# A change to a kernel

A Trainium2 kernel in Tile. Each change is traced through the code before it is run; then its result is given, and at the end why.

## The inputs

From the reference program:

~~~python
D_MODEL = 1024
BATCH = 1
SEQ = 512
DEPTH = 1
CTX_LEN = 256
GRID_W = 64
NORM_EPS = 1e-6
A_GROUPS = 8
A_WIDTH = 1024
A_GW = A_WIDTH // A_GROUPS
A_CHUNK = 128
B_HEADS = 8
B_HEAD_DIM = 128
B_WIDTH = B_HEADS * B_HEAD_DIM
B_CHUNK = 64
SHORT_CONV = 3
D_FF = 2816
FFN_CONV = 3
OFF_K = 0
OFF_V = OFF_K + B_WIDTH
OFF_BA = OFF_V + B_WIDTH
OFF_Q = OFF_BA + 4 * B_HEADS
OFF_Z = OFF_Q + B_WIDTH
OFF_U = OFF_Z + B_WIDTH
OFF_AV = OFF_U + A_WIDTH
OFF_GA = OFF_AV + A_WIDTH
OFF_GB = OFF_GA + D_MODEL
IN_COLS = OFF_GB + D_MODEL
STATE_COLS = OFF_Q
kernel_name = 'hybrid_gmlp_gdn_dit_block'
_first_inputs = setup_inputs
_narrow_inputs = setup_inputs
~~~

The reference program's inputs, by name, type and shape:

~~~text
x: float32 [1, 512, 1024]
c: float32 [1, 1024]
ctx: float32 [1, 256, 1024]
c_ctx: float32 [1024]
w_mod: float32 [1, 1024, 6144]
b_mod: float32 [1, 6144]
norm1_g: float32 [1, 1024]
w_in: float32 [1, 1024, 8224]
conv_qkv: float32 [1, 3, 3072]
a_log: float32 [1, 2, 8]
dt_bias: float32 [1, 2, 8]
onorm_g: float32 [1, 128]
w_proj_b: float32 [1, 1024, 1024]
a_ln_g: float32 [1, 1024]
a_ln_b: float32 [1, 1024]
a_ws: float32 [1, 8, 128, 128]
a_bs: float32 [1, 8, 128]
w_proj_a: float32 [1, 1024, 1024]
w_out: float32 [1, 1024, 1024]
norm2_g: float32 [1, 1024]
w_up: float32 [1, 1024, 5632]
ffn_conv_w: float32 [1, 3, 2816]
ffn_conv_b: float32 [1, 2816]
w_down: float32 [1, 2816, 1024]
final_g: float32 [1024]
~~~

## The kernel

This version passes the check below.

~~~python
from contextlib import ExitStack
import numpy as np
import concourse.bass as bass
import concourse.tile as tile
from concourse import mybir
from concourse._compat import with_exitstack
F32 = mybir.dt.float32
F32R = mybir.dt.float32r
AF = mybir.ActivationFunctionType
ALU = mybir.AluOpType
AX = mybir.AxisListType
PSUM = bass.MemoryType.PSUM
DRAM = bass.MemoryType.DRAM
P = 128
D = 1024
T = 512
TC = 256
H = 8
FF = 2816
NF = FF // P
EPS = 1e-6
V_COND = 0
V_BMOD = 16
V_N1 = 64
V_N2 = 72
V_LNG = 80
V_ON = 88
V_CQ = 89
V_FW = V_CQ + 72
V_FB = V_FW + 3 * NF
V_DTB = V_FB + NF
V_ALOG = V_DTB + 16
V_N = V_ALOG + 16
C_ID, C_LE, C_GT, C_LT, C_GE = range(5)
@with_exitstack
def block_kernel(ctx: ExitStack, tc: tile.TileContext, x, ctxin, vecs, consts, wmodA, wmodB, wk, wv, wq,
                 wba, wz, wu, wav, wga, wgb, wpa, wpb, wout, wup, wdn, aws, rows, out, dbg=None):
    nc = tc.nc
    dbg = dbg or {}
    mm = nc.tensor.matmul
    cst = ctx.enter_context(tc.tile_pool(name="cst", bufs=1))
    wp = ctx.enter_context(tc.tile_pool(name="wp", bufs=2))
    dram = ctx.enter_context(tc.tile_pool(name="dram", bufs=1, space=DRAM))
    psa = ctx.enter_context(tc.tile_pool(name="psa", bufs=3, space=PSUM))
    psp = ctx.enter_context(tc.tile_pool(name="psp", bufs=2, space=PSUM))
    pss = ctx.enter_context(tc.tile_pool(name="pss", bufs=3, space=PSUM))
    hxp = ctx.enter_context(tc.tile_pool(name="hxp", bufs=16))
    hop = ctx.enter_context(tc.tile_pool(name="hop", bufs=8))
    phase = ctx.enter_context(ExitStack())
    cur = {}
    def open_phase(name, bufs):
        cur["pool"] = phase.enter_context(tc.tile_pool(name=name, bufs=1, reuse_waits="tile"))
        cur["bufs"] = bufs
    def close_phase():
        phase.close()
    def pg(tag, name, dt=F32):
        return cur["pool"].tile([P, 512], dt, tag=tag, name=name, bufs=cur["bufs"][tag])
    def row(tag, name, dt=F32):
        return cur["pool"].tile([P, 1024], dt, tag=tag, name=name, bufs=cur["bufs"][tag])
    def hot(name, dt=F32):
        return hop.tile([P, 512], dt, tag="ho", name=name)
    def hxt(name):
        return hxp.tile([P, 512], F32R, tag="hx", name=name)
    def sm(shape, name, dt=F32):
        return cst.tile(shape, dt, tag=name, name=name)
    def acc(name):
        return psa.tile([P, 512], F32, tag="acc", name=name)
    def chb(name):
        return psp.tile([P, 512], F32, tag="pp", name=name)
    def scb(name):
        return pss.tile([P, 512], F32, tag="ps", name=name)
    def dump(name, ap):
        if name in dbg:
            nc.sync.dma_start(dbg[name], ap)
    vec = sm([P, V_N], "vec")
    nc.sync.dma_start(vec, vecs)
    cons = sm([P, 5, P], "cons")
    nc.sync.dma_start(cons, consts.rearrange("m p c -> p m c"))
    ident = cons[:, C_ID]
    ones = sm([P, P], "ones")
    nc.gpsimd.memset(ones, 1.0)
    trir = sm([P, 3, P], "trir", F32R)
    nc.vector.tensor_copy(trir, cons[:, C_GT:C_GE + 1])
    GTr, LTr, GEr = trir[:, 0], trir[:, 1], trir[:, 2]
    epsb = sm([P, 1], "epsb")
    nc.gpsimd.memset(epsb, EPS)
    condr = vec[:, V_COND:V_COND + 16]
    cond = sm([P, 8, 2], "cond")
    nc.scalar.activation(cond.rearrange("p a b -> p (a b)"), condr, AF.Silu)
    def split(dst_hi, dst_lo, src):
        nc.scalar.copy(dst_hi, src)
        nc.vector.tensor_tensor(dst_lo, src, dst_hi.bitcast(F32), op=ALU.subtract)
    def wload(src, n=1024, name="w"):
        raw = wp.tile([P, 1024], F32, tag="raw", name=f"{name}r", bufs=2)
        nc.sync.dma_start(raw[:, :n], src)
        hi = wp.tile([P, 1024], F32R, tag="hi", name=f"{name}h", bufs=2)
        lo = wp.tile([P, 1024], F32R, tag="lo", name=f"{name}l", bufs=2)
        split(hi[:, :n], lo[:, :n], raw[:, :n])
        return hi, lo
    def mm3(ps, lh, ll, rh, rl, start, stop):
        mm(ps, lhsT=lh, rhs=rh, start=start, stop=False)
        mm(ps, lhsT=lh, rhs=rl, start=False, stop=False)
        mm(ps, lhsT=ll, rhs=rh, start=False, stop=stop)
    def dense_cm(ps, w, act, m=P):
        wh, wl = w
        for k in range(8):
            mm3(ps, wh[:, k * m:(k + 1) * m], wl[:, k * m:(k + 1) * m], act(0, k), act(1, k), k == 0, k == 7)
    def dense_cm2(ps, w, act):
        wh, wl = w
        for i in range(2):
            cs = slice(i * 256, i * 256 + 256)
            for k in range(8):
                mm3(ps[:, cs], wh[:, k * P:(k + 1) * P], wl[:, k * P:(k + 1) * P], act(0, k)[:, cs], act(1, k)[:, cs], k == 0, k == 7)
    def dense_tm(pss_, ws, act, tt):
        for k0 in range(2):
            wh, wl = ws[k0]
            for ps, t in zip(pss_, tt):
                for j in range(4):
                    k = 4 * k0 + j
                    s = slice(j * 256, j * 256 + 256)
                    a, b = act(0, k)[:, t * P:(t + 1) * P], act(1, k)[:, t * P:(t + 1) * P]
                    mm(ps[:, :256], lhsT=a, rhs=wh[:, s], start=k == 0, stop=False)
                    mm(ps[:, :256], lhsT=a, rhs=wl[:, s], start=False, stop=False)
                    mm(ps[:, :256], lhsT=b, rhs=wh[:, s], start=False, stop=k == 7)
    open_phase("pa", {"u": 8, "va": 4, "m": 16, "junk": 1, "mod": 5, "macc": 2, "t": 3, "ga": 2, "wst": 2, "rw": 1, "e": 2, "u2": 2})
    AB = sm([P, 8, 4], "AB")
    def ab_tile(t, c, sh, sc):
        A, B = AB[:, t, c:c + 1], AB[:, t, 2 + c:3 + c]
        nc.vector.tensor_scalar(A, sc, vec[:, V_BMOD + 8 + t:V_BMOD + 9 + t], 1.0, op0=ALU.add, op1=ALU.add)
        nc.vector.tensor_scalar(A, A, vec[:, V_N1 + t:V_N1 + t + 1], None, op0=ALU.mult)
        nc.vector.tensor_scalar(B, sh, vec[:, V_BMOD + t:V_BMOD + t + 1], None, op0=ALU.add)
    def mod_load(q, s):
        tl = []
        for i in range(4):
            raw = row("mod", f"wm{q}{s}{i}")
            nc.sync.dma_start(raw.rearrange("p (k c) -> p k c", k=2), wmodA[i * 256:(i + 1) * 256, s * D + q * 512:s * D + q * 512 + 512].rearrange("(k p) c -> p k c", p=P))
            tl += [raw[:, :512], raw[:, 512:]]
        return tl
    def mod_pe(tls):
        mr = row("junk", "modr")
        for s in range(2):
            ps = chb(f"mod{s}")
            for k in range(8):
                mm(ps[:2], lhsT=cond[:, k], rhs=tls[s][k], start=k == 0, stop=k == 7)
            nc.scalar.copy(mr[:2, s * 512:s * 512 + 512], ps[:2])
        pt = scb("modt")
        for t in range(8):
            nc.tensor.transpose(pt[:, 2 * t:2 * t + 2], mr[:2, t * P:(t + 1) * P], ident[:2, :2])
        for t in range(4):
            for c in range(2):
                ab_tile(t, c, pt[:, 2 * t + c:2 * t + c + 1], pt[:, 8 + 2 * t + c:9 + 2 * t + c])
    def mod_dve(tls, c):
        ac_ = [pg("macc", f"macc{c}{s}") for s in range(2)]
        for k in range(8):
            for s in range(2):
                src = tls[s][k] if c == 0 else None
                if c:
                    if s == 0:
                        raw = row("mod", f"wmc{k}")
                        nc.sync.dma_start(raw.rearrange("p (s c) -> p s c", s=2), wmodA[k * P:(k + 1) * P].rearrange("p (s q c) -> p s q c", s=2, q=2)[:, :, 1])
                    src = raw[:, s * 512:s * 512 + 512]
                if k == 0:
                    nc.vector.tensor_scalar(ac_[s], src, cond[:, k, c:c + 1], None, op0=ALU.mult)
                else:
                    nc.vector.scalar_tensor_tensor(ac_[s], src, cond[:, k, c:c + 1], ac_[s], op0=ALU.mult, op1=ALU.add)
            yield
        pt = scb(f"modv{c}")
        for s in range(2):
            for t in range(4):
                mm(pt[:, 4 * s + t:4 * s + t + 1], lhsT=ac_[s][:, t * P:(t + 1) * P], rhs=ones[:, 0:1], start=True, stop=True)
        for t in range(4):
            ab_tile(4 + t, c, pt[:, t:t + 1], pt[:, 4 + t:5 + t])
    def rstd_of(ss, n, name):
        r = sm(list(ss.shape), name)
        nc.scalar.activation(r, ss, AF.Sqrt, scale=1.0 / n, bias=epsb)
        nc.vector.reciprocal(r, r)
        return r
    def normed_rows(src, nt, name, tag, jtag):
        ss = sm([P, nt], name + "ss")
        tl = []
        for t in range(nt):
            r = row(tag, f"{name}{t}")
            nc.sync.dma_start(r, src[t * P:(t + 1) * P])
            junk = row(jtag, f"{name}j{t}")
            nc.scalar.activation(junk, r, AF.Square, accum_out=ss[:, t:t + 1])
            tl.append(r)
        rs = rstd_of(ss, D, name + "rs")
        for t in range(nt):
            nc.vector.tensor_scalar(tl[t], tl[t], rs[:, t:t + 1], None, op0=ALU.mult)
        return tl
    def to_h(rows_, k, A, B, hi, lo, name, tag):
        n = len(rows_) * P
        ps = acc(name)
        for t, r in enumerate(rows_):
            nc.tensor.transpose(ps[:, t * P:(t + 1) * P], r[:, k * P:(k + 1) * P], ident)
        h = pg(tag, name + "f")
        nc.vector.tensor_scalar(h[:, :n], ps[:, :n], A, B, op0=ALU.mult, op1=ALU.add)
        nc.scalar.copy(hi, h[:, :n])
        nc.vector.tensor_tensor(lo, h[:, :n], hi.bitcast(F32), op=ALU.subtract)
    xr = normed_rows(x, 4, "x", "va", "junk")
    hx = [[], []]
    m0 = [mod_load(0, i) for i in range(2)]
    mod_pe(m0)
    m1 = [mod_load(1, i) for i in range(2)]
    for _ in mod_dve(m1, 0):
        pass
    for k in range(8):
        hi, lo = hxt(f"hxh{k}"), hxt(f"hxl{k}")
        to_h(xr, k, AB[:, k, 0:1], AB[:, k, 2:3], hi, lo, f"hx{k}", "t")
        hx[0].append(hi)
        hx[1].append(lo)
        dump(f"hx{k}", hi.bitcast(F32))
    del xr, m0, m1
    def ax(i, k):
        return hx[i][k]
    modv, gtd = [], {}
    def mod2():
        yield from mod_dve(None, 1)
        for s in range(4):
            a = row("u2", f"mac{s}")
            for k in range(8):
                raw = row("mod", f"wmb{s}{k}")
                nc.sync.dma_start(raw, wmodB[k * P:(k + 1) * P, s * D:(s + 1) * D])
                if k == 0:
                    nc.vector.tensor_scalar(a, raw, cond[:, k, 0:1], None, op0=ALU.mult)
                else:
                    nc.vector.scalar_tensor_tensor(a, raw, cond[:, k, 0:1], a, op0=ALU.mult, op1=ALU.add)
                if k < 7:
                    yield
            if s in (0, 3):
                brow = row("junk", f"brow{s}")
                nc.sync.dma_start(brow[0:1], rows[0:1, (2 + (s == 3)) * D:(3 + (s == 3)) * D])
                g = row("u2", f"gt{s}")
                for hh in range(2):
                    ps = chb(f"gtp{s}{hh}")
                    cs = slice(hh * 512, hh * 512 + 512)
                    mm(ps, lhsT=ones, rhs=a[:, cs], start=True, stop=False)
                    mm(ps, lhsT=ones[0:1, :], rhs=brow[0:1, cs], start=False, stop=True)
                    nc.scalar.copy(g[:, cs], ps)
                gtd[s] = dram.tile([P, D], F32, name=f"gtd{s}")
                nc.sync.dma_start(gtd[s], g)
            else:
                ps = chb(f"mp{s}")
                for t in range(8):
                    mm(ps[:, t:t + 1], lhsT=a[:, t * P:(t + 1) * P], rhs=ones[:, 0:1], start=True, stop=True)
                v = sm([P, 8], f"mv{s}")
                nc.vector.tensor_tensor(v, ps[:, :8], vec[:, V_BMOD + 16 + 8 * s:V_BMOD + 24 + 8 * s], op=ALU.add)
                modv.append(v)
            yield
    mod2s = mod2()
    def mod2_step(n=1):
        for _ in range(n):
            next(mod2s, None)
    va = [row("va", f"va{t}") for t in range(4)]
    vsum = sm([P, 4, 4], "vsum")
    for b in range(4):
        ws = [wload(wav[b, i]) for i in range(2)]
        avp = [(chb if t == 3 else acc)(f"av{b}{t}") for t in range(4)]
        dense_tm(avp, ws, ax, range(4))
        for t in range(4):
            ps = avp[t]
            nc.scalar.activation(va[t][:, b * 256:(b + 1) * 256], ps[:, :256], AF.Gelu_apprx_tanh, accum_out=vsum[:, t, b:b + 1])
        mod2_step(1)
    nmu = sm([P, 4], "nmu")
    nc.vector.tensor_reduce(nmu, vsum, axis=AX.X, op=ALU.add)
    nc.vector.tensor_scalar(nmu, nmu, -1.0 / D, None, op0=ALU.mult)
    vss = sm([P, 4], "vss")
    for t in range(4):
        junk = row("junk", f"vj{t}")
        nc.scalar.activation(junk, va[t], AF.Square, bias=nmu[:, t:t + 1], accum_out=vss[:, t:t + 1])
    vrs = rstd_of(vss, D, "vrs")
    for t in range(4):
        nc.vector.tensor_scalar(va[t], va[t], nmu[:, t:t + 1], vrs[:, t:t + 1], op0=ALU.add, op1=ALU.mult)
    dump("va0", va[0])
    ut = []
    for b in range(8):
        w = wload(wu[b])
        ps = acc(f"u{b}")
        dense_cm(ps, w, ax)
        u = pg("u", f"u{b}")
        nc.scalar.activation(u, ps, AF.Gelu_apprx_tanh)
        ut.append(u)
        mod2_step(1)
    dump("u0", ut[0])
    wst = [pg("wst", f"wst{i}") for i in range(2)]
    lnb = row("rw", "lnb")
    nc.sync.dma_start(lnb, rows[0:1, 0:D].broadcast_to([P, D]))
    bsr = row("junk", "bsr")
    nc.sync.dma_start(bsr[0:1], rows[0:1, D:2 * D])
    for i in range(2):
        raw = pg("t", f"aws{i}")
        nc.sync.dma_start(raw.rearrange("p (g j) -> p g j", g=4), aws[4 * i:4 * i + 4].rearrange("g i j -> i g j"))
        ps = chb(f"awt{i}")
        for g in range(4):
            nc.tensor.transpose(ps[:, g * P:(g + 1) * P], raw[:, g * P:(g + 1) * P], ident)
        nc.vector.tensor_copy(wst[i], ps)
    mh, ml = [], []
    for g in range(8):
        wg = wst[g // 4][:, (g % 4) * P:(g % 4 + 1) * P]
        pe = chb(f"E{g}")
        mm(pe[:, :P], lhsT=lnb[:, g * P:(g + 1) * P], rhs=wg, start=True, stop=False)
        mm(pe[:, :P], lhsT=ones[0:1, :], rhs=bsr[0:1, g * P:(g + 1) * P], start=False, stop=True)
        e = pg("e", f"e{g}")
        nc.vector.tensor_copy(e[:, :P], pe[:, :P])
        ps = chb(f"sp{g}")
        for n in range(4):
            mm(ps[:, n * P:(n + 1) * P], lhsT=va[n][:, g * P:(g + 1) * P], rhs=wg, start=True, stop=True)
        m = pg("t", f"m{g}")
        nc.vector.scalar_tensor_tensor(m.rearrange("p (n i) -> p n i", n=4), ps.rearrange("p (n i) -> p n i", n=4),
                                       vec[:, V_LNG + g:V_LNG + g + 1], e[:, None, :P].broadcast_to([P, 4, P]), op0=ALU.mult, op1=ALU.add)
        nc.vector.tensor_tensor(m, m, ut[g], op=ALU.mult)
        hi, lo = pg("m", f"mh{g}", F32R), pg("m", f"ml{g}", F32R)
        split(hi, lo, m)
        mh.append(hi)
        ml.append(lo)
    dump("m0", mh[0].bitcast(F32))
    del ut, va
    yad = dram.tile([8, P, T], F32, name="yad")
    def gate_a(b):
        ga = pg("ga", f"ga{b}")
        w = wload(wga[b])
        ps = acc(f"ga{b}")
        dense_cm(ps, w, ax)
        nc.scalar.activation(ga, ps, AF.Sigmoid)
        w = wload(wpa[b])
        ps = acc(f"pa{b}")
        dense_cm(ps, w, lambda i, k: (mh, ml)[i][k])
        nc.vector.tensor_tensor(ga, ps, ga, op=ALU.mult)
        nc.scalar.dma_start(yad[b], ga)
        mod2_step(4)
    for b in range(5):
        gate_a(b)
    cr = normed_rows(ctxin, 2, "c", "va", "junk")
    hch = [hot(f"hch{i}", F32R) for i in range(4)]
    hcl = [hot(f"hcl{i}", F32R) for i in range(4)]
    def ac(i, k):
        return (hch, hcl)[i][k // 2][:, (k % 2) * TC:(k % 2 + 1) * TC]
    for k in range(8):
        to_h(cr, k, AB[:, k, 1:2], AB[:, k, 3:4], ac(0, k), ac(1, k), f"hc{k}", "t")
    del cr
    nea = sm([P, 16], "nea")
    nc.scalar.activation(nea, vec[:, V_ALOG:V_ALOG + 16], AF.Exp)
    nc.vector.tensor_scalar(nea, nea, -1.0, None, op0=ALU.mult)
    wbt = wload(wba, 256, "wba")
    class Gates:
        pass
    def gates(act, nt, name):
        n = nt * 8
        G = Gates()
        G.nt = nt
        ps = acc(name + "ba")
        dense_cm(ps[:32, :nt * P], wbt, act, m=32)
        bc = pg("t", name + "bc")
        nc.scalar.copy(bc[:32, :nt * P], ps[:32, :nt * P])
        pt = chb(name + "bt")
        for t in range(nt):
            nc.tensor.transpose(pt[:, t * 32:(t + 1) * 32], bc[:32, t * P:(t + 1) * P], ident[:32, :32])
        ba = sm([P, 32, nt], name + "bat")
        nc.vector.tensor_copy(ba, pt[:, :nt * 32].rearrange("p (t c) -> p c t", c=32))
        beta = sm([P, 16, nt], name + "be")
        nc.scalar.activation(beta, ba[:, 0:16], AF.Sigmoid)
        G.beta = beta.rearrange("p (d h) t -> p d (h t)", d=2)
        g = sm([P, 16, nt], name + "g")
        q = sm([P, 16, nt], name + "q")
        y = sm([P, 16, nt], name + "y")
        nc.vector.tensor_tensor(g, ba[:, 16:32], vec[:, V_DTB:V_DTB + 16, None].broadcast_to([P, 16, nt]), op=ALU.add)
        nc.vector.scalar_tensor_tensor(q, g, -1.0, g, op0=ALU.mult, op1=ALU.min)
        nc.scalar.activation(y, q, AF.Exp)
        nc.vector.tensor_scalar(q, y, 2.0, None, op0=ALU.add)
        nc.vector.reciprocal(q, q)
        nc.vector.tensor_tensor(y, y, q, op=ALU.mult)
        nc.vector.tensor_tensor(q, y, y, op=ALU.mult)
        z = sm([P, 16, nt], name + "z")
        nc.vector.tensor_scalar(z, q, 1.0 / 19, None, op0=ALU.mult)
        for c in (17, 15, 13, 11, 9, 7, 5, 3):
            nc.vector.scalar_tensor_tensor(z, z, 1.0 / c, q, op0=ALU.add, op1=ALU.mult)
        nc.vector.scalar_tensor_tensor(z, z, 1.0, y, op0=ALU.add, op1=ALU.mult)
        nc.vector.tensor_scalar(z, z, 2.0, None, op0=ALU.mult)
        nc.vector.scalar_tensor_tensor(g, g, 0.0, z, op0=ALU.max, op1=ALU.add)
        nc.vector.tensor_tensor(g, g, nea[:, :, None].broadcast_to([P, 16, nt]), op=ALU.mult)
        gf = g.rearrange("p (d h) t -> p d (h t)", d=2)
        ghi = sm([P, 2, n], name + "gh", F32R)
        glo = sm([P, 2, n], name + "gl")
        nc.vector.tensor_copy(ghi, gf)
        nc.vector.tensor_tensor(glo, gf, ghi.bitcast(F32), op=ALU.subtract)
        G.ghi, G.glo = ghi.bitcast(F32), glo
        pe = chb(name + "ex")
        for i, (m, d) in enumerate(((C_LE, 0), (C_GE, 1), (C_GT, 0), (C_LT, 1))):
            mm(pe[:, i * n:(i + 1) * n], lhsT=cons[:, m], rhs=gf[:, d], start=True, stop=True)
        mm(pe[:, 4 * n:6 * n], lhsT=ones, rhs=gf.rearrange("p d n -> p (d n)"), start=True, stop=True)
        ex = sm([P, 6, n], name + "exs")
        nc.scalar.activation(ex.rearrange("p a n -> p (a n)"), pe[:, :6 * n], AF.Exp)
        G.egc, G.egd, G.ege = ex[:, 0:2], ex[:, 2:4], ex[:, 4:6]
        G.ssk, G.ssq = sm([P, n], name + "ssk"), sm([P, n], name + "ssq")
        G.rk = sm([P, n], name + "rk")
        G.sneg = sm([P, 2, n], name + "sneg")
        G.s = sm([P, 2, n], name + "s")
        G.coef = sm([P, n], name + "coef")
        dump(name + "g", g)
        dump(name + "be", beta)
        return G
    GX = gates(ax, 4, "x")
    GC = gates(ac, 2, "c")
    for b in range(5, 8):
        gate_a(b)
    mod2_step(99)
    B2, A2 = modv
    nc.vector.scalar_tensor_tensor(A2, A2, 1.0, vec[:, V_N2:V_N2 + 8], op0=ALU.add, op1=ALU.mult)
    del mh, ml
    close_phase()
    open_phase("pd", {"kq": 8, "v": 2, "tok": 8, "mat": 8, "yb": 2, "xv": 1, "gr": 3, "gm": 2, "cv": 2})
    def conv(ps, j, dst, n, name):
        y = pg("cv", name)
        nc.scalar.activation(y[:, :n], ps[:, :n], AF.Copy, scale=vec[:, V_CQ + 24 + j:V_CQ + 25 + j])
        nc.vector.scalar_tensor_tensor(y[:, 1:n], ps[:, :n - 1], vec[:, V_CQ + j:V_CQ + j + 1], y[:, 1:n], op0=ALU.mult, op1=ALU.add)
        nc.vector.scalar_tensor_tensor(y[:, :n - 1], ps[:, 1:n], vec[:, V_CQ + 48 + j:V_CQ + 49 + j], y[:, :n - 1], op0=ALU.mult, op1=ALU.add)
        nc.scalar.activation(dst, y[:, :n], AF.Silu)
    class Unit:
        pass
    def project(heads, act, n, with_q, name):
        per = 512 // n
        units = []
        for u0 in range(0, len(heads), per):
            U = Unit()
            U.hs = heads[u0:u0 + per]
            for nm, wsrc, off in (("k", wk, 0), ("q", wq, 16), ("v", wv, 8))[:]:
                if nm == "q" and not with_q:
                    continue
                dst = pg("v" if nm == "v" else "kq", f"{name}{nm}{u0}")
                for i, h in enumerate(U.hs):
                    w = wload(wsrc[h])
                    ps = acc(f"{name}{nm}{h}")
                    dense_cm(ps[:, :n], w, act)
                    conv(ps, off + h, dst[:, i * n:(i + 1) * n], n, f"{name}cv{h}")
                setattr(U, nm, dst)
            units.append(U)
        return units
    def sumsq(ps, dst, name):
        sq = pg("gr", name)
        for i in range(4):
            nc.scalar.activation(sq[:, i * P:(i + 1) * P], ps[:, i * P:(i + 1) * P], AF.Square, accum_out=dst[:, i:i + 1])
    def tr4(src, name):
        ps = chb(name)
        for i in range(4):
            nc.tensor.transpose(ps[:, i * P:(i + 1) * P], src[:, i * P:(i + 1) * P], ident)
        return ps
    def p3(ap, a=4):
        return ap.rearrange("p (a b) -> p a b", a=a)
    def delta_prep(units, G, with_q, name):
        nt = G.nt
        c0 = units[0].hs[0] * nt
        gs = slice(c0, c0 + 8)
        for i, U in enumerate(units):
            U.c = slice(c0 + 4 * i, c0 + 4 * i + 4)
            ps = tr4(U.k, f"{name}kt{i}")
            U.kt = pg("tok", f"{name}ktok{i}")
            nc.scalar.copy(U.kt, ps)
            sumsq(ps, G.ssk[:, U.c], f"{name}sk{i}")
            if with_q:
                ps = tr4(U.q, f"{name}qt{i}")
                sumsq(ps, G.ssq[:, U.c], f"{name}sq{i}")
        ve = nc.vector
        ve.tensor_scalar(G.rk[:, gs], G.ssk[:, gs], EPS, None, op0=ALU.add)
        ve.reciprocal(G.ssk[:, gs], G.rk[:, gs])
        nc.scalar.activation(G.rk[:, gs], G.rk[:, gs], AF.Sqrt)
        for d in range(2):
            ve.tensor_tensor(G.s[:, d, gs], G.beta[:, d, gs], G.ssk[:, gs], op=ALU.mult)
        ve.tensor_scalar(G.sneg[:, :, gs], G.s[:, :, gs], -1.0, None, op0=ALU.mult)
        ve.tensor_tensor(G.coef[:, gs], G.egc[:, 1, gs], G.s[:, 1, gs], op=ALU.mult)
        YF, YB, XB = row("mat", f"{name}YF"), row("yb", f"{name}YB"), row("mat", f"{name}XB")
        KQ = [row("mat", f"{name}KQ{d}") for d in range(2)] if with_q else None
        comp = cur["pool"].tile([P, 16, 32], F32, tag="comp", name=f"{name}comp", bufs=1)
        nc.gpsimd.memset(XB, 0.0)
        for i, U in enumerate(units):
            ps = tr4(U.v, f"{name}vt{i}")
            U.vf = pg("tok", f"{name}vf{i}")
            for s in range(4):
                sl = slice(s * P, s * P + P)
                nc.scalar.activation(U.vf[:, sl], ps[:, sl], AF.Copy, scale=G.rk[:, c0 + 4 * i + s:c0 + 4 * i + s + 1])
            del U.v
            def gamma(lhs, mask, d, nm):
                ps = chb(f"{name}{nm}{i}")
                for q, g in enumerate((G.ghi, G.glo)):
                    r = pg("gr", f"{name}{nm}r{i}{q}", F32R)
                    nc.gpsimd.tensor_tensor(p3(r), cons[:, mask:mask + 1].broadcast_to([P, 4, P]),
                                            g[:, d, U.c, None].broadcast_to([P, 4, P]), op=ALU.mult)
                    mm(ps, lhsT=lhs, rhs=r, start=q == 0, stop=q == 1)
                gm = pg("gm", f"{name}{nm}m{i}")
                nc.scalar.activation(gm, ps, AF.Exp)
                return gm
            s8 = slice(i * 512, i * 512 + 512)
            g0 = chb(f"{name}G0{i}")
            for s in range(4):
                sl = slice(s * P, s * P + P)
                mm(g0[:, sl], lhsT=U.k[:, sl], rhs=U.k[:, sl], start=True, stop=True)
            gf = gamma(GTr, C_LE, 0, "gf")
            for s in range(4):
                sl = slice(s * P, s * P + P)
                c = c0 + 4 * i + s
                ve.scalar_tensor_tensor(YF[:, i * 512 + s * P:i * 512 + s * P + P], g0[:, sl], G.sneg[:, 0, c:c + 1], gf[:, sl], op0=ALU.mult, op1=ALU.mult)
            gb2 = gamma(GEr, C_LT, 1, "gc")
            for s in range(4):
                sl = slice(s * P, s * P + P)
                c = c0 + 4 * i + s
                ve.scalar_tensor_tensor(YB[:, i * 512 + s * P:i * 512 + s * P + P], g0[:, sl], G.sneg[:, 1, c:c + 1], gb2[:, sl], op0=ALU.mult, op1=ALU.mult)
            if with_q:
                kq0 = chb(f"{name}KQ0{i}")
                for s in range(4):
                    sl = slice(s * P, s * P + P)
                    mm(kq0[:, sl], lhsT=U.k[:, sl], rhs=U.q[:, sl], start=True, stop=True)
                ve.tensor_tensor(KQ[0][:, s8], kq0, gf, op=ALU.mult)
                gb1 = gamma(LTr, C_GE, 1, "gb")
                ve.tensor_tensor(KQ[1][:, s8], kq0, gb1, op=ALU.mult)
                for d, sg in ((0, 1), (1, -1)):
                    nc.gpsimd.affine_select(out=p3(KQ[d][:, s8]), in_=p3(KQ[d][:, s8]), pattern=[[0, 4], [sg, P]],
                                            compare_op=ALU.is_ge, fill=0.0, base=0, channel_multiplier=-sg)
            nc.gpsimd.affine_select(out=p3(YF[:, s8]), in_=p3(YF[:, s8]), pattern=[[0, 4], [1, P]],
                                    compare_op=ALU.is_gt, fill=0.0, base=0, channel_multiplier=-1)
            for d, Y in enumerate((YF, YB)):
                Y3 = p3(Y[:, s8])
                for b in range(4):
                    bs = slice(32 * b, 32 * b + 32)
                    nc.gpsimd.affine_select(out=comp[bs, d * 8 + 4 * i:d * 8 + 4 * i + 4], in_=Y3[bs, :, bs], pattern=[[0, 4], [1, 32]],
                                            compare_op=ALU.is_gt, fill=0.0, base=0, channel_multiplier=-1)
        sc = dram.tile([64, 1024], F32, tag="sc", name=f"{name}sc", bufs=2)
        nc.sync.dma_start(sc.rearrange("(m b) (r c) -> (b r) m c", b=4, c=32), comp)
        pr = cur["pool"].tile([64, 32, 32], F32, tag="pr", name=f"{name}pr", bufs=1)
        nc.sync.dma_start(pr.rearrange("q r c -> q (r c)"), sc)
        nc.vector.memset(pr.rearrange("q r c -> q (r c)")[:, ::33], 1.0)
        for k in range(30, 0, -1):
            tmp = cur["pool"].tile([64, 256], F32, tag="tmp", name=f"{name}t{k}", bufs=2)
            n = 31 - k
            t3 = tmp[:, :k * n].rearrange("q (r c) -> q r c", r=k)
            ve.tensor_tensor(t3, pr[:, 0:k, k:k + 1].broadcast_to([64, k, n]), pr[:, k:k + 1, k + 1:32].broadcast_to([64, k, n]), op=ALU.mult)
            ve.tensor_tensor(pr[:, 0:k, k + 1:32], pr[:, 0:k, k + 1:32], t3, op=ALU.add)
        sc2 = dram.tile([64, 1024], F32, tag="sc2", name=f"{name}sc2", bufs=2)
        nc.sync.dma_start(sc2, pr.rearrange("q r c -> q (r c)"))
        c2 = cur["pool"].tile([P, 16, 32], F32, tag="c2", name=f"{name}c2", bufs=1)
        nc.sync.dma_start(c2, sc2.rearrange("(m b) (r c) -> (b r) m c", b=4, c=32))
        cT = cur["pool"].tile([P, 16, 32], F32, tag="cT", name=f"{name}cT", bufs=1)
        ve.transpose(cT.rearrange("p m c -> p (m c)"), c2.rearrange("p m c -> p (m c)"))
        XV = pg("xv", f"{name}XV")
        nc.gpsimd.memset(XV, 0.0)
        YF3, YB3, XB3, XV3 = p3(YF, 8), p3(YB, 8), p3(XB, 8), p3(XV, 8)
        dump(name + "YF", YF)
        dump(name + "c2", c2)
        Fm, Bm = slice(0, 8), slice(8, 16)
        zt = cur["pool"].tile([P, 16, 32], F32, tag="zt", name=f"{name}zt", bufs=1)
        pz = [scb(f"{name}pz{j}") for j in range(2)]
        for j in range(2):
            a, b = 2 * j, 2 * j + 1
            sa, sb = slice(32 * a, 32 * a + 32), slice(32 * b, 32 * b + 32)
            for m in range(16):
                Y3 = YF3 if m < 8 else YB3
                mm(pz[j][sb, m * 32:m * 32 + 32], lhsT=Y3[sa, m % 8, sb], rhs=cT[sa, m], start=True, stop=True)
            nc.scalar.copy(zt[sb].rearrange("p m c -> p (m c)"), pz[j][sb])
        px = [scb(f"{name}px{j}") for j in range(2)]
        for j in range(2):
            a, b = 2 * j, 2 * j + 1
            sa, sb = slice(32 * a, 32 * a + 32), slice(32 * b, 32 * b + 32)
            for m in range(16):
                ms = slice(m * 32, m * 32 + 32)
                fwd = m < 8
                if fwd or j == 1:
                    mm(px[j][sa, ms], lhsT=zt[sb, m], rhs=c2[sb, m], start=True, stop=True)
                if (not fwd) or j == 0:
                    mm(px[j][sb, ms], lhsT=c2[sb, m], rhs=zt[sb, m], start=True, stop=True)
            p16 = px[j].rearrange("p (m c) -> p m c", m=16)
            ve.tensor_copy(YF3[sa, :, sb], p16[sa, Fm])
            nc.scalar.copy(XB3[sb, :, sa], p16[sb, Bm])
            if j == 0:
                ve.tensor_copy(XV3[sb, :, 0:32], p16[sb, Fm])
            else:
                ve.tensor_copy(XV3[sa, :, 32:64], p16[sa, Bm])
        for b in range(4):
            bs = slice(32 * b, 32 * b + 32)
            nc.scalar.copy(YF3[bs, :, bs], c2[bs, Fm])
            nc.scalar.copy(XB3[bs, :, bs], cT[bs, Bm])
            lb = slice(32 * (b % 2), 32 * (b % 2) + 32)
            ve.tensor_copy(XV3[bs, :, lb], cT[bs, Fm] if b < 2 else c2[bs, Bm])
        lo64, hi64 = slice(0, 64), slice(64, 128)
        z2 = [YB3[:, :, 0:64], YB3[:, :, 64:128]]
        for d in range(2):
            pz2 = scb(f"{name}pz2{d}")
            for s in range(8):
                mm(pz2[hi64, s * 64:s * 64 + 64], lhsT=(YF3, YB3)[d][lo64, s, hi64], rhs=XV3[lo64, s] if d == 0 else XB3[lo64, s, lo64], start=True, stop=True)
            (nc.scalar.copy if d == 0 else ve.tensor_copy)(z2[d][hi64], p3(pz2, 8)[hi64])
        for d in range(2):
            px2 = scb(f"{name}px2{d}")
            for s in range(8):
                ss = slice(s * 64, s * 64 + 64)
                if d == 0:
                    mm(px2[lo64, ss], lhsT=z2[d][hi64, s], rhs=YF3[hi64, s, hi64], start=True, stop=True)
                else:
                    mm(px2[hi64, ss], lhsT=XV3[hi64, s], rhs=z2[d][hi64, s], start=True, stop=True)
            if d == 0:
                nc.scalar.copy(YF3[lo64, :, hi64], p3(px2, 8)[lo64])
            else:
                ve.tensor_copy(XB3[hi64, :, lo64], p3(px2, 8)[hi64])
        dump(name + "XF", YF)
        dump(name + "XB", XB)
        return (YF3, XB3), KQ
    SS = {}
    def small(tag, name, bufs):
        return cur["pool"].tile([P, P], F32, tag=tag, name=name, bufs=bufs)
    def scan(units, G, X, KQ, name, opages=None):
        nt = G.nt
        heads = [(U, i, h) for U in units for i, h in enumerate(U.hs)]
        h0 = heads[0][2]
        for step in range(nt):
            for (U, i, h) in heads:
                for d in range(2):
                    t = step if d == 0 else nt - 1 - step
                    nm = f"{name}{h}{d}{t}"
                    gsl = (h - h0) * nt + t
                    sl = slice((i * nt + t) * P, (i * nt + t + 1) * P)
                    c = h * nt + t
                    cc = slice(c, c + 1)
                    S = SS.get((h, d))
                    v = U.vf[:, sl]
                    if d == 1:
                        v = small("vb", nm + "vb", 3)
                        nc.gpsimd.tensor_scalar(v, U.vf[:, sl], G.s[:, 1, cc], None, op0=ALU.mult)
                    kd = small("kd", nm + "kd", 3)
                    nc.gpsimd.tensor_scalar(kd, U.kt[:, sl], G.egd[:, d, cc], None, op0=ALU.mult)
                    pA = scb(nm + "A")
                    ks, qs, ow, ds = (pA[:, j * P:(j + 1) * P] for j in range(4))
                    if S is not None:
                        mm(ks, lhsT=U.k[:, sl], rhs=S, start=True, stop=True)
                        R = small("R", nm + "R", 3)
                        coef = G.egc[:, 0, cc] if d == 0 else G.coef[:, cc]
                        nc.vector.scalar_tensor_tensor(R, ks, coef, v, op0=ALU.mult, op1=ALU.subtract)
                        if KQ is not None:
                            mm(qs, lhsT=U.q[:, sl], rhs=S, start=True, stop=True)
                    else:
                        R = v
                    mm(ks, lhsT=X[d][:, gsl], rhs=R, start=True, stop=True)
                    w = small("w", nm + "w", 3)
                    if d == 0:
                        nc.scalar.activation(w, ks, AF.Copy, scale=(G.s if S is None else G.sneg)[:, 0, cc])
                    else:
                        nc.scalar.activation(w, ks, AF.Copy, scale=1.0 if S is None else -1.0)
                    if KQ is None or step < nt - 1:
                        mm(ds, lhsT=kd, rhs=w, start=True, stop=True)
                        S2 = small("S", nm + "S", 20)
                        if S is None:
                            nc.vector.tensor_copy(S2, ds)
                        else:
                            nc.vector.scalar_tensor_tensor(S2, S, G.ege[:, d, cc], ds, op0=ALU.mult, op1=ALU.add)
                        SS[(h, d)] = S2
                    if KQ is not None:
                        mm(ow, lhsT=KQ[d][:, gsl * P:(gsl + 1) * P], rhs=w, start=True, stop=True)
                        o = opages[h][:, t * P:(t + 1) * P]
                        if step < nt // 2:
                            nc.scalar.activation(o, qs, AF.Copy, scale=G.egc[:, d, cc])
                        else:
                            nc.vector.scalar_tensor_tensor(o, qs, G.egc[:, d, cc], o, op0=ALU.mult, op1=ALU.add)
                        nc.vector.tensor_tensor(o, ow, o, op=ALU.add)
    for g in range(2):
        units = project(list(range(4 * g, 4 * g + 4)), ac, TC, False, f"c{g}")
        X, _ = delta_prep(units, GC, False, f"c{g}")
        scan(units, GC, X, None, f"cs{g}")
    for h in range(2):
        for d in range(2):
            dump(f"S{h}{d}", SS[(h, d)])
    op = {}
    for g in range(4):
        units = project([2 * g, 2 * g + 1], ax, T, True, f"x{g}")
        X, KQ = delta_prep(units, GX, True, f"x{g}")
        for h in (2 * g, 2 * g + 1):
            op[h] = hot(f"o{h}")
        scan(units, GX, X, KQ, f"xs{g}", op)
    dump("o0", op[0])
    zt = []
    for b in range(8):
        w = wload(wz[b])
        ps = acc(f"z{b}")
        dense_cm(ps, w, ax)
        if b % 2 == 0:
            z2_ = row("mat", f"z{b}")
        z = z2_[:, (b % 2) * 512:(b % 2 + 1) * 512]
        nc.scalar.activation(z, ps, AF.Silu)
        zt.append(z)
    gb = []
    for b in range(8):
        w = wload(wgb[b])
        ps = acc(f"gb{b}")
        dense_cm(ps, w, ax)
        g = pg("kq", f"gb{b}")
        nc.scalar.activation(g, ps, AF.Sigmoid)
        gb.append(g)
    del hx
    oz = [[], []]
    for h in range(8):
        sq = pg("gr", f"osq{h}")
        nc.scalar.activation(sq, op[h], AF.Square)
        ms = sm([P, 4], f"oms{h}")
        nc.vector.tensor_reduce(ms, p3(sq), axis=AX.X, op=ALU.add)
        dq = sm([P, 4], f"odq{h}")
        nc.vector.tensor_scalar(dq, GX.ssq[:, 4 * h:4 * h + 4], EPS, P * EPS, op0=ALU.add, op1=ALU.mult)
        nc.vector.scalar_tensor_tensor(ms, ms, 1.0 / P, dq, op0=ALU.mult, op1=ALU.add)
        nc.scalar.activation(ms, ms, AF.Sqrt)
        nc.vector.reciprocal(ms, ms)
        nc.vector.tensor_tensor(p3(op[h]), p3(op[h]), ms[:, :, None].broadcast_to([P, 4, P]), op=ALU.mult)
        ps = tr4(op[h], f"ozt{h}")
        nc.vector.scalar_tensor_tensor(zt[h], ps, vec[:, V_ON:V_ON + 1], zt[h], op0=ALU.mult, op1=ALU.mult)
        hi, lo = hxt(f"ozh{h}"), hxt(f"ozl{h}")
        split(hi, lo, zt[h])
        oz[0].append(hi)
        oz[1].append(lo)
        del op[h]
    dump("oz0", oz[0][0].bitcast(F32))
    yy = [[], []]
    for b in range(8):
        w = wload(wpb[b])
        ps = acc(f"pb{b}")
        dense_cm(ps, w, lambda i, k: oz[i][k])
        ya = pg("cv", f"ya{b}")
        nc.sync.dma_start(ya, yad[b])
        nc.vector.tensor_tensor(gb[b], ps, gb[b], op=ALU.mult)
        nc.vector.tensor_tensor(ya, ya, gb[b], op=ALU.add)
        hi = pg("tok", f"yh{b}", F32R)
        if b % 2 == 0:
            yl2 = row("mat", f"yl{b}", F32R)
        lo = yl2[:, (b % 2) * 512:(b % 2 + 1) * 512]
        split(hi, lo, ya)
        yy[0].append(hi)
        yy[1].append(lo)
    del oz, gb
    dump("y0", yy[0][0].bitcast(F32))
    gt1 = row("yb", "gt1")
    nc.sync.dma_start(gt1, gtd[0])
    x2 = []
    ss2, rs2 = sm([P, 4], "ss2"), sm([P, 4], "rs2")
    x2d = dram.tile([4, P, D], F32, name="x2d")
    h2 = [[hxt(f"h2{i}{k}") for k in range(8)] for i in "hl"]
    for hf in range(2):
        tt = (2 * hf, 2 * hf + 1)
        for t in tt:
            r = row("mat", f"x2{t}")
            nc.sync.dma_start(r, x[t * P:(t + 1) * P])
            x2.append(r)
        for b in range(4):
            ws = [wload(wout[b, i]) for i in range(2)]
            bs = slice(b * 256, b * 256 + 256)
            wop = [acc(f"wo{b}{t}") for t in tt]
            dense_tm(wop, ws, lambda i, k: yy[i][k], tt)
            for ps, t in zip(wop, tt):
                tmp = pg("cv", f"wot{b}{t}")
                nc.vector.tensor_tensor(tmp[:, :256], ps[:, :256], gt1[:, bs], op=ALU.mult)
                nc.vector.tensor_tensor(x2[t][:, bs], x2[t][:, bs], tmp[:, :256], op=ALU.add)
        for t in tt:
            dump(f"x2{t}", x2[t])
            nc.sync.dma_start(x2d[t], x2[t])
            jk = row("mat", f"x2j{t}")
            nc.scalar.activation(jk, x2[t], AF.Square, accum_out=ss2[:, t:t + 1])
            nc.scalar.activation(rs2[:, t:t + 1], ss2[:, t:t + 1], AF.Sqrt, scale=1.0 / D, bias=epsb)
            nc.vector.reciprocal(rs2[:, t:t + 1], rs2[:, t:t + 1])
            nc.vector.tensor_scalar(x2[t], x2[t], rs2[:, t:t + 1], None, op0=ALU.mult)
        cs = slice(hf * 256, hf * 256 + 256)
        for k in range(8):
            to_h([x2[t] for t in tt], k, A2[:, k:k + 1], B2[:, k:k + 1], h2[0][k][:, cs], h2[1][k][:, cs], f"h2{hf}{k}", "cv")
    del yy
    del x2
    close_phase()
    open_phase("pf", {"x2": 4, "j": 3, "g": 36, "t": 3, "gt": 1})
    gx = [[], []]
    for f in range(NF):
        w = wload(wup[f])
        ps = acc(f"fa{f}")
        (dense_cm2 if f < 2 else dense_cm)(ps, w, lambda i, k: h2[i][k])
        a = pg("t", f"fa{f}")
        a3, s3 = p3(a, 8), p3(ps, 8)
        nc.scalar.activation(a, ps, AF.Identity, scale=vec[:, V_FW + NF + f:V_FW + NF + f + 1], bias=vec[:, V_FB + f:V_FB + f + 1])
        nc.vector.scalar_tensor_tensor(a3[:, :, 1:], s3[:, :, :-1], vec[:, V_FW + f:V_FW + f + 1], a3[:, :, 1:], op0=ALU.mult, op1=ALU.add)
        nc.vector.scalar_tensor_tensor(a3[:, :, :-1], s3[:, :, 1:], vec[:, V_FW + 2 * NF + f:V_FW + 2 * NF + f + 1], a3[:, :, :-1], op0=ALU.mult, op1=ALU.add)
        nc.scalar.activation(a, a, AF.Gelu_apprx_tanh)
        w = wload(wup[NF + f])
        ps = acc(f"fb{f}")
        (dense_cm2 if f < 2 else dense_cm)(ps, w, lambda i, k: h2[i][k])
        nc.vector.tensor_tensor(a, ps, a, op=ALU.mult)
        hi, lo = (hot(f"g{i}{f}", F32R) if f < 4 else pg("g", f"g{i}{f}", F32R) for i in "hl")
        split(hi, lo, a)
        gx[0].append(hi)
        gx[1].append(lo)
    del h2
    gt2, fg = row("gt", "gt2"), row("j", "fg")
    nc.sync.dma_start(gt2, gtd[3])
    x2 = [row("x2", f"x2r{t}") for t in range(4)]
    for t in range(4):
        nc.sync.dma_start(x2[t], x2d[t])
    nc.sync.dma_start(fg, rows[0:1, 4 * D:5 * D].broadcast_to([P, D]))
    ss3 = sm([P, 4], "ss3")
    for b in range(4):
        bs = slice(b * 256, b * 256 + 256)
        last = b == 3
        pss4 = [(chb if t == 3 else acc if b % 2 == 0 else scb)(f"dn{b}{t}") for t in range(4)]
        def down(t, k0, wh, wl, nk):
            for j in range(nk):
                k = k0 + j
                s = slice(j * 256, j * 256 + 256)
                a, c = gx[0][k][:, t * P:(t + 1) * P], gx[1][k][:, t * P:(t + 1) * P]
                mm(pss4[t][:, :256], lhsT=a, rhs=wh[:, s], start=k == 0, stop=False)
                mm(pss4[t][:, :256], lhsT=a, rhs=wl[:, s], start=False, stop=False)
                mm(pss4[t][:, :256], lhsT=c, rhs=wh[:, s], start=False, stop=k == NF - 1)
        ws = []
        for k0 in range(0, NF, 4):
            nk = min(4, NF - k0)
            w = wload(wdn[b, :, k0 * 256:(k0 + nk) * 256], nk * 256)
            for t in range(4):
                down(t, k0, *w, nk)
        for t in range(4):
            tmp = pg("t", f"dnt{b}{t}")
            nc.vector.tensor_tensor(tmp[:, :256], pss4[t][:, :256], gt2[:, bs], op=ALU.mult)
            nc.vector.tensor_tensor(x2[t][:, bs], x2[t][:, bs], tmp[:, :256], op=ALU.add)
    for t in range(4):
        j = row("j", f"fj{t}")
        nc.scalar.activation(j, x2[t], AF.Square, accum_out=ss3[:, t:t + 1])
        r = sm([P, 1], f"rs3{t}")
        nc.scalar.activation(r, ss3[:, t:t + 1], AF.Sqrt, scale=1.0 / D, bias=epsb)
        nc.vector.reciprocal(r, r)
        nc.vector.scalar_tensor_tensor(j, x2[t], r, fg, op0=ALU.mult, op1=ALU.mult)
        nc.sync.dma_start(out[t * P:(t + 1) * P], j)
def _cm(w):
    k, n = w.shape
    return w.reshape(k // P, P, n // P, P).transpose(2, 1, 0, 3).reshape(n // P, P, k)
def _tm(w):
    k, n = w.shape
    return w.reshape(2, 4, P, n // 256, 256).transpose(3, 0, 2, 1, 4).reshape(n // 256, 2, P, 1024)
def _ch(v):
    return v.reshape(-1, P).T
def layout(i):
    a = {}
    w_in = i["w_in"][0]
    wm = i["w_mod"][0]
    a["x"] = i["x"][0]
    a["ctxin"] = i["ctx"][0]
    vecs = np.zeros((P, V_N), np.float32)
    vecs[:, V_COND:V_COND + 16:2] = _ch(i["c"][0])
    vecs[:, V_COND + 1:V_COND + 16:2] = _ch(i["c_ctx"])
    vecs[:, V_BMOD:V_BMOD + 48] = _ch(i["b_mod"][0])
    vecs[:, V_N1:V_N1 + 8] = _ch(i["norm1_g"][0])
    vecs[:, V_N2:V_N2 + 8] = _ch(i["norm2_g"][0])
    vecs[:, V_LNG:V_LNG + 8] = _ch(i["a_ln_g"][0])
    vecs[:, V_ON] = i["onorm_g"][0]
    vecs[:, V_CQ:V_CQ + 72] = _ch(i["conv_qkv"][0])
    vecs[:, V_FW:V_FW + 3 * NF] = _ch(i["ffn_conv_w"][0])
    vecs[:, V_FB:V_FB + NF] = _ch(i["ffn_conv_b"][0])
    vecs[:, V_DTB:V_DTB + 16] = i["dt_bias"][0].reshape(-1)
    vecs[:, V_ALOG:V_ALOG + 16] = i["a_log"][0].reshape(-1)
    a["vecs"] = vecs
    r = np.arange(P)
    a["consts"] = np.stack([r[:, None] == r, r[:, None] <= r, r[:, None] > r, r[:, None] < r, r[:, None] >= r]).astype(np.float32)
    a["wmodA"] = wm[:, :2048]
    a["wmodB"] = wm[:, 2048:]
    off = {"wk": 0, "wv": 1024, "wq": 2080, "wz": 3104, "wu": 4128, "wav": 5152, "wga": 6176, "wgb": 7200}
    for n in ("wk", "wv", "wq", "wz", "wu", "wav", "wga", "wgb"):
        s = w_in[:, off[n]:off[n] + 1024]
        a[n] = _tm(s) if n == "wav" else _cm(s)
    a["wba"] = w_in[:, 2048:2080].reshape(8, P, 32).transpose(1, 0, 2).reshape(P, 256)
    a["wpa"] = _cm(i["w_proj_a"][0])
    a["wpb"] = _cm(i["w_proj_b"][0])
    a["wout"] = _tm(i["w_out"][0])
    a["wup"] = _cm(i["w_up"][0])
    a["wdn"] = i["w_down"][0].reshape(NF, P, 4, 256).transpose(2, 1, 0, 3).reshape(4, P, NF * 256)
    a["aws"] = i["a_ws"][0]
    bm = i["b_mod"][0]
    a["rows"] = np.concatenate([i["a_ln_b"][0], i["a_bs"][0].reshape(-1), bm[2048:3072], bm[5120:6144], i["final_g"]])[None]
    return {k: np.ascontiguousarray(v) for k, v in a.items()}
_ORDER = ["x", "ctxin", "vecs", "consts", "wmodA", "wmodB", "wk", "wv", "wq", "wba", "wz", "wu", "wav", "wga", "wgb",
          "wpa", "wpb", "wout", "wup", "wdn", "aws", "rows"]
def kernel(**inputs):
    import concourse.bacc as _bacc
    from concourse.bass_utils import run_bass_kernel_spmd as _run
    arrays = layout({k: np.asarray(v) for k, v in inputs.items()})
    nc = _bacc.Bacc("TRN2", target_bir_lowering=False, num_devices=1)
    args = [nc.dram_tensor(n, arrays[n].shape, mybir.dt.from_np(arrays[n].dtype), kind="ExternalInput").ap() for n in _ORDER]
    o = nc.dram_tensor("out", (T, D), F32, kind="ExternalOutput").ap()
    with tile.TileContext(nc) as tc:
        block_kernel(tc, *args, o)
    r = _run(nc, [arrays], core_ids=[0])
    return r.results[0]["out"].reshape(1, T, D)
~~~

## The check

Each version is built for the chip and then run in the instruction-level simulator with its race detector on. The run must end, and the outputs must be finite and agree with the reference within bounds. A version can fail by a data race, a semaphore race, a deadlock, NaN or inf, wrong values, a read of memory that it has not written, or a refusal by the build. The simulator fills memory that was never written with NaN and refuses most reads of bytes that still belong to an earlier tile. Tile gives a tile its slot at its first write; tiles of one tag take their slots in the order in which the code first writes them, while other ready work may be reordered; a deadlock over slots is found when the kernel is built. The race detector takes semaphore waits and drains, with what follows from them, as order. Queue order serves between TensorE's matmuls and transposes, except in the row-tile case below; on another engine it does not order a compute instruction's write after an earlier compute instruction's read, whatever the distance. It also counts as data races, when nothing orders them, two engines on one PSUM bank and 32-partition quadrant, reads included; two matmuls from different row tiles of one tiling mode into one bank and quadrant; and two Pool instructions in which different Q7 cores both read or both write the same 16 partitions, the cores being counted from each operand's start partition. A wait on an engine's compute instruction covers its earlier compute instructions. Most reads of SBUF or PSUM bytes last written under another tensor's name are refused, padding included.

## Change 1, to the kernel above

~~~diff
--- before.py
+++ after.py
@@ -202,9 +202,10 @@
     m0 = [mod_load(0, i) for i in range(2)]
     mod_pe(m0)
     m1 = [mod_load(1, i) for i in range(2)]
-    for _ in mod_dve(m1, 0):
-        pass
     for k in range(8):
+        if k == 4:
+            for _ in mod_dve(m1, 0):
+                pass
         hi, lo = hxt(f"hxh{k}"), hxt(f"hxl{k}")
         to_h(xr, k, AB[:, k, 0:1], AB[:, k, 2:3], hi, lo, f"hx{k}", "t")
         hx[0].append(hi)
@@ -734,36 +735,49 @@
     ss2, rs2 = sm([P, 4], "ss2"), sm([P, 4], "rs2")
     x2d = dram.tile([4, P, D], F32, name="x2d")
     h2 = [[hxt(f"h2{i}{k}") for k in range(8)] for i in "hl"]
-    for hf in range(2):
+    def w_out_block(hf, b):
         tt = (2 * hf, 2 * hf + 1)
-        for t in tt:
-            r = row("mat", f"x2{t}")
-            nc.sync.dma_start(r, x[t * P:(t + 1) * P])
-            x2.append(r)
-        for b in range(4):
-            ws = [wload(wout[b, i]) for i in range(2)]
-            bs = slice(b * 256, b * 256 + 256)
-            wop = [acc(f"wo{b}{t}") for t in tt]
-            dense_tm(wop, ws, lambda i, k: yy[i][k], tt)
-            for ps, t in zip(wop, tt):
-                tmp = pg("cv", f"wot{b}{t}")
-                nc.vector.tensor_tensor(tmp[:, :256], ps[:, :256], gt1[:, bs], op=ALU.mult)
-                nc.vector.tensor_tensor(x2[t][:, bs], x2[t][:, bs], tmp[:, :256], op=ALU.add)
+        if b == 0:
+            for t in tt:
+                r = row("mat", f"x2{t}")
+                nc.sync.dma_start(r, x[t * P:(t + 1) * P])
+                x2.append(r)
+        ws = [wload(wout[b, i]) for i in range(2)]
+        bs = slice(b * 256, b * 256 + 256)
+        wop = [acc(f"wo{b}{t}") for t in tt]
+        dense_tm(wop, ws, lambda i, k: yy[i][k], tt)
+        for ps, t in zip(wop, tt):
+            tmp = pg("cv", f"wot{b}{t}")
+            nc.vector.tensor_tensor(tmp[:, :256], ps[:, :256], gt1[:, bs], op=ALU.mult)
+            nc.vector.tensor_tensor(x2[t][:, bs], x2[t][:, bs], tmp[:, :256], op=ALU.add)
+    def norm2(hf):
+        tt = (2 * hf, 2 * hf + 1)
         for t in tt:
             dump(f"x2{t}", x2[t])
             nc.sync.dma_start(x2d[t], x2[t])
-            jk = row("mat", f"x2j{t}")
+            jk = row("yb", f"x2j{t}")
             nc.scalar.activation(jk, x2[t], AF.Square, accum_out=ss2[:, t:t + 1])
             nc.scalar.activation(rs2[:, t:t + 1], ss2[:, t:t + 1], AF.Sqrt, scale=1.0 / D, bias=epsb)
             nc.vector.reciprocal(rs2[:, t:t + 1], rs2[:, t:t + 1])
             nc.vector.tensor_scalar(x2[t], x2[t], rs2[:, t:t + 1], None, op0=ALU.mult)
+    def h2_half(hf):
         cs = slice(hf * 256, hf * 256 + 256)
         for k in range(8):
-            to_h([x2[t] for t in tt], k, A2[:, k:k + 1], B2[:, k:k + 1], h2[0][k][:, cs], h2[1][k][:, cs], f"h2{hf}{k}", "cv")
+            to_h([x2[t] for t in (2 * hf, 2 * hf + 1)], k, A2[:, k:k + 1], B2[:, k:k + 1], h2[0][k][:, cs], h2[1][k][:, cs], f"h2{hf}{k}", "cv")
+    for b in range(4):
+        w_out_block(0, b)
+    w_out_block(1, 0)
+    norm2(0)
+    w_out_block(1, 1)
+    w_out_block(1, 2)
+    h2_half(0)
+    w_out_block(1, 3)
+    norm2(1)
+    h2_half(1)
     del yy
     del x2
     close_phase()
-    open_phase("pf", {"x2": 4, "j": 3, "g": 36, "t": 3, "gt": 1})
+    open_phase("pf", {"x2": 4, "j": 4, "g": 36, "t": 3, "gt": 1})
     gx = [[], []]
     for f in range(NF):
         w = wload(wup[f])
@@ -790,7 +804,8 @@
     for t in range(4):
         nc.sync.dma_start(x2[t], x2d[t])
     nc.sync.dma_start(fg, rows[0:1, 4 * D:5 * D].broadcast_to([P, D]))
-    ss3 = sm([P, 4], "ss3")
+    ss3 = sm([P, 4, 2], "ss3")
+    junk3 = row("j", "junk3")
     for b in range(4):
         bs = slice(b * 256, b * 256 + 256)
         last = b == 3
@@ -806,21 +821,41 @@
         ws = []
         for k0 in range(0, NF, 4):
             nk = min(4, NF - k0)
-            w = wload(wdn[b, :, k0 * 256:(k0 + nk) * 256], nk * 256)
-            for t in range(4):
-                down(t, k0, *w, nk)
+            src = wdn[b, :, k0 * 256:(k0 + nk) * 256]
+            if not last:
+                w = wload(src, nk * 256)
+                for t in range(4):
+                    down(t, k0, *w, nk)
+            elif k0 >= 16:
+                ws.append((k0, *wload(src, nk * 256), nk))
+            else:
+                raw = wp.tile([P, 1024], F32, tag="raw", name=f"dl{k0}", bufs=2)
+                nc.sync.dma_start(raw, src)
+                for j in range(2):
+                    hi, lo = hxt(f"dlh{k0}{j}"), hxt(f"dll{k0}{j}")
+                    split(hi, lo, raw[:, j * 512:j * 512 + 512])
+                    ws.append((k0 + 2 * j, hi, lo, 2))
         for t in range(4):
+            if last:
+                for w in ws:
+                    down(t, *w)
             tmp = pg("t", f"dnt{b}{t}")
             nc.vector.tensor_tensor(tmp[:, :256], pss4[t][:, :256], gt2[:, bs], op=ALU.mult)
             nc.vector.tensor_tensor(x2[t][:, bs], x2[t][:, bs], tmp[:, :256], op=ALU.add)
-    for t in range(4):
-        j = row("j", f"fj{t}")
-        nc.scalar.activation(j, x2[t], AF.Square, accum_out=ss3[:, t:t + 1])
-        r = sm([P, 1], f"rs3{t}")
-        nc.scalar.activation(r, ss3[:, t:t + 1], AF.Sqrt, scale=1.0 / D, bias=epsb)
-        nc.vector.reciprocal(r, r)
-        nc.vector.scalar_tensor_tensor(j, x2[t], r, fg, op0=ALU.mult, op1=ALU.mult)
-        nc.sync.dma_start(out[t * P:(t + 1) * P], j)
+            if b == 2:
+                nc.scalar.activation(junk3[:, :768], x2[t][:, :768], AF.Square, accum_out=ss3[:, t, 0:1])
+            if not last:
+                continue
+            nc.scalar.activation(junk3[:, 768:], x2[t][:, bs], AF.Square, accum_out=ss3[:, t, 1:2])
+            r = sm([P, 1], f"rs3{t}")
+            nc.vector.tensor_tensor(r, ss3[:, t, 0:1], ss3[:, t, 1:2], op=ALU.add)
+            nc.scalar.activation(r, r, AF.Sqrt, scale=1.0 / D, bias=epsb)
+            nc.vector.reciprocal(r, r)
+            j = row("j", f"fj{t}")
+            for q in range(2):
+                qs = slice(q * 512, q * 512 + 512)
+                nc.vector.scalar_tensor_tensor(j[:, qs], x2[t][:, qs], r, fg[:, qs], op0=ALU.mult, op1=ALU.mult)
+                (nc.sync if q == 0 else nc.scalar).dma_start(out[t * P:(t + 1) * P, qs], j[:, qs])
 def _cm(w):
     k, n = w.shape
     return w.reshape(k // P, P, n // P, P).transpose(2, 1, 0, 3).reshape(n // P, P, k)
~~~

### Trace

1. Hunks in the diff's order.
   - Hunk 1 moves the drain of `mod_dve(m1, 0)` inside the `k` loop, just before `k == 4`. It touches `AB`, tags `mod`, `macc`, `t`, `hx`, and PSUM tags `acc` and `ps`.
   - Hunk 2 splits the output projection into `w_out_block`, `norm2` and `h2_half`, interleaves the two halves, and moves `x2j` from `mat` to `yb`. It touches `mat`, `yb`, `cv`, `hx`, `acc`, `x2d`.
   - Hunk 3 raises `j` in phase `pf` from 3 to 4.
   - Hunk 3 gives `ss3` shape `[P, 4, 2]` and adds `junk3`.
   - Hunk 4 keeps the last block's weights resident (16 `hx` tiles plus two `wload` pairs), runs t outermost for b = 3, splits the square sum, and stores each row tile in two halves on two queues.

2. Does an early `to_h` read an unwritten `AB` entry? For k = 0..3 it reads `AB[:, k, 0:1]` and `AB[:, k, 2:3]`. `mod_pe` ends with `ab_tile(t, c, ...)` for `t in range(4)`, c = 0 and 1, so columns 0..3 exist. At k = 4 the generator runs to its end and `ab_tile(4 + t, c, ...)` writes 4..7 for c = 0; k = 4..7 read after that. The context entries 4..7 for c = 1 still come from `mod_dve(None, 1)` at the first `mod2_step`, before `cr` is used.

3. Slots in hunk 1. `m1` writes eight `mod` rows over five slots: four for s = 0, then row 0 of s = 1. At k = 0 and 1 `mod_dve` needs rows s0i0 and s1i0, both inside the first five. The `to_h` calls now ahead of it use `va`, `acc`, `t` and `hx`, none of which waits for `mod` or `macc`. No cycle can form between them.

4. Python scope in hunk 2. `w_out_block` only calls `x2.append`, so `x2` stays the enclosing list. Blocks (0, 0) and (1, 0) append t = 0, 1 and then 2, 3, so `x2[t]` matches. All calls precede `del yy` and `del x2`; the later `x2 = [row("x2", ...)]` rebinds it after the last helper call.

5. `mat`, 8 slots. Before the projection, `z0, z2, z4, z6` and four `yl` rows have been written. The last access to the z rows is `split(hi, lo, zt[h])`, before the `wpb` loop. Then x20 and x21 make six live rows with `yl`. Block (1, 0) now brings x22 and x23 before `norm2(0)`: 4 + 4 = 8, exactly full. A ninth `mat` row for `x2j0` would wait on `yl`, whose last reader is block (1, 3). Is there such a row? `jk = row("yb", ...)` leaves `mat`, so there is none.

6. `yb`, 2 slots: `gt1` holds one until block (1, 3). The other last served a `YB` of `delta_prep`, whose final readers are the `z2` matmuls. `x2j0` to `x2j3` pass through it one at a time, each needing only the preceding Square to finish. None waits for `gt1`.

7. Order of values. `norm2(0)` runs after blocks (0, 0..3), so columns 0..1023 of x20 and x21 are complete; it stores them to `x2d` before the in-place scaling, and Tile orders that write after the DMA's read. Block (1, 0) in between touches only x22 and x23. `h2_half(0)` follows `norm2(0)`, and `norm2(1)` follows block (1, 3). Column ranges 0:256 and 256:512 are both filled for all 16 `h2` tiles. Their first write needs the `oz` slots, last read in the `wpb` loop, already behind.

8. `cv` (2) and `acc` (3) during interleaving: each block takes two `acc` banks, evacuated by its own vector multiplies; each `to_h` takes one. First writes follow code order and every holder's reader comes before the next taker. `yy` stays in `tok` and `mat`, untouched by `h2_half(0)`.

9. Space. `pf`: 16384 + 16384 + 73728 + 6144 + 4096 = 116736 bytes per partition. `pd`: the listed tags give 94208; comp, pr, tmp, c2, cT and zt add 14336; the small tiles add 16384, giving 124928. The later phase is still smaller than `pd`, so the raised `j` adds nothing to the peak. `ss3` goes from 16 to 32 bytes, within the 32-byte padding.

10. `j`, 4 slots: `fg`, `junk3`, then `fj0` and `fj1`; `fj2` waits for `fj0`'s two stores, `fj3` for `fj1`'s. The stores depend on nothing later. `junk3` is never read, and its slot is not needed by a later tile.

11. Last block's weights. For k0 = 0, 4, 8, 12 there are two pairs each: 4 × 4 = 16 `hx` tiles against 16 slots. `h2` tiles were last read in the up projection at f = 21, so these can be granted. Raw columns 0:512 and 512:1024 hold k0, k0+1 and k0+2, k0+3. The tuple `(k0 + 2 * j, hi, lo, 2)` makes `down` slice `hi[:, 0:256]` and `[:, 256:512]`: in bounds and the right k. For 16 and 20 the tuple `(k0, *wload(src, nk * 256), nk)` unpacks as k0, wh, wl, nk. Both `hi`/`lo` slots of `wp` are then held, with no later `wload`. At k0 = 20 only 512 columns are read, all written.

12. Accumulation at b = 3: each t visits k = 0, 1, ..., 15, 16..19, 20, 21. `start=k == 0` fires once, `stop` at 21. t = 0, 1, 2 use three `ps` banks and t = 3 a `pp` bank. By the Trainium skill's PSUM page a `first_mm` clears the bank it writes; each group has its own bank, so none clears another's bits. The vector evacuation of t = 0 is on a different bank from the matmuls of t = 1.

13. Square sum. At b = 2 columns 0:768 of `x2[t]` have received blocks 0, 1 and 2, so `[:, :768]` is final. At b = 3, `bs` is 768:1024, matching `junk3[:, 768:]`. Both `ss3` columns are written before `tensor_tensor(r, ...)`; then Sqrt with 1/D and `epsb`, then the reciprocal, as in the old formula. Operands are fp32 SBUF columns. The Square reads columns that the b = 3 update does not write.

14. Stores. Each half of `j` is written by vector, then sent by sync (q = 0) or scalar (q = 1) to disjoint columns of `out`. The cross-engine waits are Tile's, and both source and destination are `[128, 512]` fp32. All 1024 columns of all four row tiles are covered.

15. Weighing. No fault emerges. The tightest changed placement is x22 and x23 taking the last `mat` slots before `norm2(0)`, closed by `jk = row("yb", f"x2j{t}")`; next is the exact fill of 16 `hx` slots, closed by the earlier end of `h2`'s reads. The remaining risk is an unprinted builder rule about slot reuse. The forecast is a pass.

Verdict before the run: it passes the check (chance of passing: 92 in 100).

### Result

The version passed the check.

## Why change 1 passed

A near version deadlocked:

~~~text
DeadlockException: Deadlock detected!
Tile x2j0_9005 (needed by I-9006, InstActivation from kernel.py::759) is waiting for a slot of tag 'mat' of pool 'pd' (bufs=8); all of that tag's slots are held by x20_8656, x21_8658, x22_8932, x23_8934, yl0_8363, yl2_8440, yl4_8517, yl6_8594.
Tile wh_9350 (needed by I-9352, InstTensorCopy from kernel.py::91) is waiting for a slot of tag 'hi' of pool 'wp' (bufs=2); all of that tag's slots are held by wh_9210, wh_9216.
Tile wr_9468 (needed by I-9469, InstDMACopy from kernel.py::95) is waiting for a slot of tag 'raw' of pool 'wp' (bufs=2); all of that tag's slots are held by wr_9348, wr_9408.
[cut]
~~~

From that version to this one:

~~~diff
--- before.py
+++ after.py
@@ -756,5 +756,5 @@
             dump(f"x2{t}", x2[t])
             nc.sync.dma_start(x2d[t], x2[t])
-            jk = row("mat", f"x2j{t}")
+            jk = row("yb", f"x2j{t}")
             nc.scalar.activation(jk, x2[t], AF.Square, accum_out=ss2[:, t:t + 1])
             nc.scalar.activation(rs2[:, t:t + 1], ss2[:, t:t + 1], AF.Sqrt, scale=1.0 / D, bias=epsb)
~~~

The riskiest place is tag `mat` of phase `pd`, with 8 slots. Four hold `yl0`, `yl2`, `yl4` and `yl6`, whose last readers are the matmuls of `w_out_block(1, 3)`. `x20` and `x21` take two more. The change calls `w_out_block(1, 0)` before `norm2(0)`, so `x22` and `x23` fill the last two. A scratch row for `norm2(0)` would be the ninth.

The line `jk = row("yb", f"x2j{t}")` puts it in `yb` instead, where `gt1` occupies one of two slots and the other's old `YB` is finished.

The near version differs only in writing `row("mat", ...)`. Its message says `x2j0` waits for a `mat` slot, and its eight holders are exactly these tiles. The `yl` rows cannot be released before later output blocks read them. Those blocks stand after `norm2(0)`.

The old kernel could keep this scratch in `mat`, because `x22` and `x23` were loaded only after the first half's norm: 4 + 2 + 2 scratch rows made 8.

In the last block, the 16 resident weight tiles match the 16 `hx` slots, free once `h2` has been read.

On a chip. No chip run of this version is shown, and a pass in the simulator leaves that open.

The trace in hindsight. The forecast was right, and step 5 decided it: it counted eight holders and named the missing ninth, which the near message confirms tile by tile.

Step 1's "Hunk 3 raises `j`" is false: that line stands in the second of four hunks.

Step 2's "at the first `mod2_step`" is false: `mod_dve` yields after each of eight k, so the c = 1 entries come at the ninth advance, in the `ut` loop at b = 4, still before `cr`.

Step 10's "`fj3` for `fj1`'s" is false as a necessity: `junk3` has its last write before `fj3`'s first, so its slot may serve.

Step 6's "pass through it one at a time" is likewise no necessity for `x2j2` and `x2j3`: `gt1` is last read in block (1, 3), before `norm2(1)`, so its slot may serve too.

Step 13's "The Square reads columns that the b = 3 update does not write" holds only for the Square at b = 2: the one at b = 3 reads `x2[t][:, bs]`, which that update has just written, and Tile orders it after the write.

The sums of step 9 recount correctly. The pass settles step 15's doubt about slot reuse when building.

To carry over. When a reordering loads the next half's tiles before the current half's norm, count the holders of each tag at every first write in the new order, and check that no new tile waits on one whose last reader comes later in the code and itself depends, by data or through the order of slots, on the new tile.
